# A change to a kernel

A Trainium2 kernel in Tile. Each change is traced through the code before it is run; then its result is given, and at the end why.

## The inputs

From the reference program:

~~~python
D_MODEL = 1024
BATCH = 1
SEQ = 256
DEPTH = 1
CHUNK = 64
N_HEADS_A = 4
HEAD_DIM_A = 64
WIDTH_A = N_HEADS_A * 2 * HEAD_DIM_A
Q_BLOCK = 128
N_HEADS_B = 8
HEAD_DIM_B = 64
WIDTH_B = N_HEADS_B * HEAD_DIM_B
N_PREV_CHUNKS = 8
REL_CLIP = 128
IN_COLS = 3 * WIDTH_A + 3 * WIDTH_B + 2 * D_MODEL
N_EXPERTS = 32
TOP_K = 4
D_FF = 1024
SWIGLU_ALPHA = 1.702
SWIGLU_LIMIT = 7.0
EXPERT_BLOCK = 128
DEEPNORM_ALPHA = (2 * DEPTH) ** 0.25
DEEPNORM_BETA = (8 * DEPTH) ** -0.25
LN_EPS = 1e-5
DEPTH_2 = 2
CONV_DIM = D_MODEL // 2
CONV_WIDTH = 3
HG_HEADS = 4
HG_DK = 128
HG_DV = (D_MODEL // 2) // HG_HEADS
HG_FDIM = HG_HEADS * HG_DK
HG_WIDTH = HG_HEADS * HG_DV
SB_HEADS = 16
SB_HEAD_DIM = D_MODEL // SB_HEADS
SB_WIDTH = SB_HEADS * SB_HEAD_DIM
D_FF_2 = 4 * D_MODEL
N_EVEN = (DEPTH_2 + 1) // 2
N_ODD = DEPTH_2 // 2
AB_IN = 3 * CONV_DIM + 2 * HG_FDIM + 2 * HG_WIDTH
AB_MIX = CONV_DIM + HG_WIDTH
EPS = 1e-6
_drawn_inputs = setup_inputs
def setup_inputs(seed=0):
    out = dict(first_inputs(seed))
    for name, value in second_inputs(seed + 1).items():
        if name != "x":
            out[name + "_2"] = value
    return out
def setup_inputs(seed=0):
    import zlib
    import numpy as np
    out = dict(_drawn_inputs(seed))
    spreads = {}
    factors = {'b_gate': 8.0,
     'lambda_q1': 24.707,
     'lambda_k1': 3.845,
     'lambda_q2': 4.682,
     'lambda_k2': 6.963,
     'subln_w': 5.234,
     'rel_bias': 8.0,
     'w_branch_b': 2.9,
     'b_router': 8.0,
     'b_exp_in': 8.0,
     'b_exp_out': 8.0,
     'norm_mix_2': 4.687,
     'norm_mlp_2': 23.16,
     'hg_norm_2': 64.0,
     'lb_logits_2': 7.597,
     'q_norm_2': 200.0,
     'k_norm_2': 200.0,
     'w_qkv_2': 8.0,
     'w_out_c_2': 8.0}
    for name, (base, spread) in spreads.items():
        noise = np.random.default_rng([zlib.crc32(name.encode()), seed]).standard_normal(out[name].shape)
        drawn = base * np.exp(spread * noise) if base else spread * noise
        out[name] = __import__('jax').numpy.asarray(drawn.astype(out[name].dtype))
    for name, factor in factors.items():
        out[name] = (out[name] * factor).astype(out[name].dtype)
    return out
~~~

## The kernel

This version passes the check below. Parts that the changes do not touch are left out, as marked.

~~~python
import math
from contextlib import ExitStack, contextmanager
import concourse.bass as bass
import concourse.tile as tile
from concourse import mybir
from concourse.bass import ds
from concourse._compat import with_exitstack
F32 = mybir.dt.float32
F32R = mybir.dt.float32r
I32 = mybir.dt.int32
U32 = mybir.dt.uint32
AF = mybir.ActivationFunctionType
ALU = mybir.AluOpType
AX = mybir.AxisListType
ET = mybir.EngineType
D = 1024
NE = 32
CAP = 64
ALPHA = 2.0 ** 0.25
LAM_INIT = 0.8 - 0.6 * math.exp(0.0)
NEG = -1.0e30
class Fill:
    def __init__(self):
        self.q = []
        self.rate = 1.0
        self.due = 0.0
    def add(self, g):
        self.q.append(g)
    def tick(self):
        self.due += self.rate
        while self.due >= 1.0:
            self.due -= 1.0
            self.one()
    def one(self):
        while self.q:
            try:
                next(self.q[0])
                return True
            except StopIteration:
                self.q.pop(0)
        return False
    def drain(self):
        while self.one():
            pass
        self.due = 0.0
class Spare:
    def __init__(self, first, second):
        self.first, self.second = first, second
    def __getitem__(self, key):
        _, r, c = key
        if r == 0:
            return self.first[:, c]
        q = c.start // 1024
        return self.second[q][:, c.start - 1024 * q:c.stop - 1024 * q]
# ... lines 55 to 61 left out
):
    nc = tc.nc
    V, S, G, T = nc.vector, nc.scalar, nc.gpsimd, nc.tensor
    PSUM = bass.MemoryType.PSUM
    const = ctx.enter_context(tc.tile_pool(name="const", bufs=1))
    act = ctx.enter_context(tc.tile_pool(name="act", bufs=1))
    ring = ctx.enter_context(tc.tile_pool(name="ring", bufs=3))
    wsp = ctx.enter_context(tc.tile_pool(name="wsp", bufs=2))
    t2 = ctx.enter_context(tc.tile_pool(name="t2", bufs=8))
    accp = ctx.enter_context(tc.tile_pool(name="accp", bufs=5))
    sm = ctx.enter_context(tc.tile_pool(name="sm", bufs=10))
    pp = ctx.enter_context(tc.tile_pool(name="pp", bufs=4, space=PSUM))
    dram = ctx.enter_context(tc.tile_pool(name="dram", bufs=1, space=bass.MemoryType.DRAM))
    def bank(name="bank", tag="b"):
        return pp.tile([128, 512], F32, tag=tag, name=name)
    def tmp(name, n=512, dt=F32):
        return t2.tile([128, 512], dt, tag="t", name=name)[:, :n]
    def small(name, n=32):
        return sm.tile([128, 64], F32, tag="m", name=name)[:, :n]
    def dump(name, ap):
        if dbg is not None and name in dbg:
            nc.sync.dma_start(dbg[name], ap)
    def bc_rows(src, n):
        return bass.AP(tensor=src.tensor, offset=src.offset, ap=[[0, 128], [1, n]])
    def rows_of(src, n, w=128):
        return bass.AP(tensor=src.tensor, offset=src.offset, ap=[[w, n], [1, w]])
# ... lines 88 to 91 left out
    x_tm = act.tile([128, 2, 1024], F32, name="x_tm")
    h1 = act.tile([128, 2, 1024], F32, name="h1")
    bcs = act.tile([128, 2, 1024], F32, name="bcs")
# ... lines 95 to 98 left out
    ident = const.tile([128, 128], F32, name="ident")
# ... lines 100 to 102 left out
    def wload(src, shape_str, pool=None, parts=1, pin=False, **kw):
        s = (pool or ring).tile([128, 4096], F32, tag="w", name="w")
        n = 1
        for d in src.shape[1:]:
            n *= d
        view = s[:, 0:n].rearrange(shape_str, **kw)
        k = src.shape[1] // parts
        for i in range(parts):
            ins = nc.sync.dma_start(view[:, i * k:(i + 1) * k], src[:, i * k:(i + 1) * k])
            mark["SP"] = ins.ins
            if pin:
                tc.keep_in_program_order(ins)
        return view
    def wcols(w, c0, ncol, k0=0, kc=8, pool=None, parts=1, pin=False):
        return wload(w[k0 * 128:(k0 + kc) * 128, c0:c0 + ncol].rearrange("(k p) n -> p k n", p=128),
                     "p (k n) -> p k n", k=kc, pool=pool, parts=parts, pin=pin)
# ... lines 119 to 123 left out
    raw1, raw2, rb = [accp.tile([128, 512], F32, tag="a", name=n) for n in ("raw1", "raw2", "rb")]
# ... lines 125 to 139 left out
    zero = const.tile([128, 1], F32, name="zero")
    V.memset(zero, 0.0)
    mhalf = const.tile([128, 1], F32, name="mhalf")
    V.memset(mhalf, -0.5)
    def rsqrt(dst, src, eps, scale=1.0):
        n = dst.shape[1]
        v, y, u = small("rsq_v", n), small("rsq_y", n), small("rsq_u", n)
        V.tensor_scalar(v, src, scale, eps, op0=ALU.mult, op1=ALU.add)
        V.tensor_scalar(u.bitcast(I32), v.bitcast(I32), 1, None, op0=ALU.arith_shift_right)
        V.tensor_scalar(y.bitcast(I32), u.bitcast(I32), -1.0, 1597463007.0, op0=ALU.mult, op1=ALU.add)
        for i in range(3):
            V.tensor_tensor(u, y, y, op=ALU.mult)
            V.scalar_tensor_tensor(u, v, -0.5, u, op0=ALU.mult, op1=ALU.mult)
            V.scalar_tensor_tensor(dst if i == 2 else y, u, 1.5, y, op0=ALU.add, op1=ALU.mult)
    def rsqrt_g(dst, src, eps, scale=1.0):
        n = dst.shape[1]
        v = small("rsq_v", n)
        V.tensor_scalar(v, src, scale, eps, op0=ALU.mult, op1=ALU.add)
        mark["G"] = G.tensor_tensor(dst, v, mhalf.to_broadcast([128, n]), op=ALU.pow).ins
    def stats(src, t, mv, name):
        st = small(name + "st", 12).rearrange("p (a k) -> p a k", a=2)
        for a in range(2):
            V.bn_stats(st[:, a, :], src[:, a * 512:(a + 1) * 512])
        return V.bn_aggr(mv[:, t, :], st).ins
    def split(hi, lo, src):
        mark["S"] = S.copy(hi, src).ins
        mark["V"] = V.tensor_tensor(lo, src, hi.bitcast(F32), op=ALU.subtract).ins
        return mark["V"]
    def two(a, c):
        return a[:, c:c + 2, :].rearrange("p a t -> p (a t)")
    def fm(src, evac, name, c0=0, n=8, tag="b"):
        for c in range(c0, c0 + n, 2):
            p = bank(name, tag)
            for t in range(2):
                for cc in range(2):
                    T.transpose(p[:, cc * 256 + t * 128:cc * 256 + (t + 1) * 128], src(t, c + cc), ident)
            last = evac(c, p)
            if c == c0:
                mark["first"] = last
        return last
    def evac_affine(xh, xl, g, b, keep=None):
        def f(c, p):
            v = tmp("aff") if keep is None else two(keep, c)
            S.activation(v[:, 0:256], p[:, 0:256], AF.Identity, bias=b[:, c:c + 1], scale=g[:, c:c + 1])
            V.tensor_scalar(v[:, 256:512], p[:, 256:512], g[:, c + 1:c + 2], b[:, c + 1:c + 2],
                            op0=ALU.mult, op1=ALU.add)
            if xh is not None:
                return split(two(xh, c), two(xl, c), v)
        return f
    hold, ready, deferred = [], [], []
    def wsplit(ws, k, n0):
        if ready:
            return ready.pop(0)
        wh = wsp.tile([128, 2, 512], F32R, tag="wh", name="wh")
        wl = wsp.tile([128, 2, 512], F32R, tag="wl", name="wl")
        with ExitStack() as held:
            for ins in hold.pop(0) if hold else ():
                held.enter_context(tc.issue_after(ins))
            split(wh, wl, ws[:, k:k + 2, n0:n0 + 512])
        return wh, wl
    def gemm_a(xh, xl, wk, outs, first=True, last=True):
        n = len(wk)
        for i in range(0, n, 2):
            ws, k, n0, _ = wk[i]
# ... lines 204 to 233 left out
    def whole(ws, n0=0, ks=range(8)):
        return [(ws, k, n0, k) for k in ks]
    def gemm_wide(ah, al, tiles, outs, side=iter(()), done=lambda n, t: None, cut=False):
        for i, (ws, c) in enumerate(tiles):
            if i == len(tiles) - 1:
                gemm_tail(ah, al, ws, c, outs, first=i == 0, done=done, cut=cut)
                return
            for n in range(2):
                gemm_a(ah, al, [(ws, k, 512 * n, c + k) for k in range(4)], outs[n], first=i == 0, last=False)
            next(side, None)
            fill.drain()
    def pieces(n, t, split=True):
        return [slice(0, 256), slice(256, 512)] if split and n == 1 and t == 1 else [slice(0, 512)]
# ... lines 247 to 266 left out
    def banks(name):
        return [bank(name, "g") for _ in range(2)]
    st1 = ExitStack()
    st2 = ExitStack()
    ring2 = st2.enter_context(tc.tile_pool(name="ring2", bufs=4, reuse_waits="tile"))
    ring3 = st2.enter_context(tc.tile_pool(name="ring3", bufs=1, reuse_waits="tile"))
    p1 = st1.enter_context(tc.tile_pool(name="p1", bufs=1))
    bias_b0 = p1.tile([128, 5, 256], F32, name="bias")
    xhl = ring2.tile([128, 2, 8, 256], F32R, tag="w", name="xhl")
    ohl = ring2.tile([128, 2, 2, 4, 256], F32R, tag="w", name="ohl")
    qk = ring2.tile([128, 4096], F32, tag="w", name="qk")
    vab = ring2.tile([128, 4096], F32, tag="w", name="vab")
    wa_t1 = ring3.tile([128, 2, 4, 512], F32, tag="w", name="wa")
# ... lines 280 to 282 left out
    def bias_b(h):
        return bias_b0[:, h] if h < 5 else bias_b1[:, h - 5]
# ... lines 285 to 296 left out
    vT0 = const.tile([128, 16], F32, name="vT0")
# ... lines 298 to 303 left out
    def spread(*srcs, eng=nc.sync):
        for i, v in enumerate(srcs):
            n = 2048 // len(srcs)
            eng.dma_start(bflat[:, i * n:(i + 1) * n], bc_rows(v, n))
    slot_i = const.tile([128, 64], F32, name="slot_i")
    G.iota(slot_i, pattern=[[1, 64]], base=0, channel_multiplier=0, allow_small_or_imprecise_dtypes=True)
    def qk_block(ws, i):
        o = banks("qkp")
        end = gemm_b(xh, xl, ws, 0, o)
        for m in range(2):
            dst = two(qkT[:, i], 2 * m)
            if i % 2 == 0:
                moved = S.activation(dst, o[m], AF.Copy, scale=0.125)
            else:
                moved = S.copy(dst, o[m])
        return end, moved.ins
    def v_block(ws, dst):
        o = banks("vp")
        gemm_a(xh, xl, whole(ws), o)
        for t in range(2):
            S.copy(dst[:, t], o[t])
# ... lines 325 to 327 left out
    with tc.issue_after(first_end):
        vT = const.tile([128, 128], F32, name="vT")
# ... lines 330 to 332 left out
        abT = const.tile([128, 96], F32, name="abT")
# ... lines 334 to 337 left out
    with tc.issue_after(after_v):
# ... lines 339 to 341 left out
        extd = dram.tile([8, 384], F32, name="extd")
# ... lines 343 to 347 left out
    with tc.issue_after(after_v), tc.issue_after(after_s):
        u_lt = const.tile([128, 128], F32, name="u_lt")
        V.tensor_scalar(u_lt, jp[:, 0:128], 0.0, None, op0=ALU.is_gt)
        ones = const.tile([128, 128], F32, name="ones")
# ... lines 352 to 356 left out
    with tc.issue_after(after_v), tc.issue_after(first_move):
        lam = const.tile([128, 1], F32, name="lam")
# ... lines 359 to 364 left out
        sub8 = const.tile([128, 1], F32, name="sub8")
        V.tensor_scalar(sub8, vT[:, 100:101], 1.0 - LAM_INIT, None, op0=ALU.mult)
    rtoe = h1.rearrange("p t n -> p (t n)").rearrange("p (h k) -> p h k", h=8)
    def softmax_pair(s, ps, bias_aps, nk, l, slope=1.0):
        for c in range(2):
            V.scalar_tensor_tensor(s[:, c, :nk], bias_aps[c], slope, ps[c][:, :nk], op0=ALU.mult, op1=ALU.add)
        m = small("smx", 2)
        V.tensor_reduce(m, s[:, :, :nk], axis=AX.X, op=ALU.max)
        nm_ = small("nm", 2)
        V.tensor_scalar(nm_, m, -1.0, None, op0=ALU.mult)
        for c in range(2):
            S.activation(s[:, c, :nk], s[:, c, :nk], AF.Exp, bias=nm_[:, c:c + 1], accum_out=l[:, c:c + 1])
    def scores(a, h, t):
        nk = 128 * (t + 1)
        ps = []
        for c in range(2):
            p = bank("sc")
            T.matmul(p[:, :nk], qkT[64 * c:64 * c + 64, a, h, t * 128:(t + 1) * 128],
                     qkT[64 * c:64 * c + 64, a + 1, h, 0:nk], start=True, stop=True)
            ps.append(p)
        return nk, ps
    def chain_a():
        ss = [small("ss", 4) for _ in range(2)]
        units = [(t, h) for t in range(2) for h in range(4)]
        held = {}
# ... lines 390 to 402 left out
        def second(u):
            t, h = u
            s = held.pop(u)
            p = bank("aT")
            for kt in range(t + 1):
                T.transpose(p[:, kt * 128:(kt + 1) * 128], s[:, 0, kt * 128:(kt + 1) * 128], ident)
            aT = tmp("aT", 256)
            S.copy(aT[:, :128 * (t + 1)], p[:, :128 * (t + 1)])
            held[u] = s, aT
        def third(u):
            t, h = u
            s, aT = held.pop(u)
            o = bank("oa")
            for kt in range(t + 1):
                T.matmul(o[:, 0:128], aT[:, kt * 128:(kt + 1) * 128], vA[:, kt, h * 128:(h + 1) * 128],
                         start=kt == 0, stop=kt == t)
            V.tensor_copy(oA[:, t, h * 128:(h + 1) * 128], o[:, 0:128])
            S.activation(s[:, 1, 0:128], o[:, 0:128], AF.Square, accum_out=ss[t][:, h:h + 1])
        def fin(t):
            r4 = small("r4", 4)
            rsqrt(r4, ss[t], 1e-5, 1.0 / 128.0)
            o3 = oA[:, t].rearrange("p (h d) -> p h d", h=4)
            V.tensor_tensor(o3, o3, r4[:, :, None].to_broadcast([128, 4, 128]), op=ALU.mult)
            p = bank("oaT")
            for h in range(4):
                T.transpose(p[:, h * 128:(h + 1) * 128], oA[:, t, h * 128:(h + 1) * 128], ident)
            v = tmp("oaS")
            V.tensor_scalar(v, p, sub8, None, op0=ALU.mult)
            split(ohl[:, 0, 0, :, t * 128:(t + 1) * 128], ohl[:, 0, 1, :, t * 128:(t + 1) * 128],
                  v.rearrange("p (h q) -> p h q", h=4))
        for i in range(len(units) + 2):
            if i < len(units):
                first(units[i])
                yield
            if 0 < i <= len(units):
                second(units[i - 1])
            if i > 1:
# ... lines 440 to 446 left out
    def chain_b():
        pT, held = {}, {}
        def first(j, t):
            nk, ps = scores(2, j, t)
            s = tmp("sB").rearrange("p (c k) -> p c k", c=2)
            l, r = small("l", 2), small("r", 2)
            softmax_pair(s, ps, [bias_b(2 * j + c)[:, 256 - nk:256] for c in range(2)], nk, l)
            V.reciprocal(r, l)
            for c in range(2):
                V.tensor_scalar(s[:, c, :nk], s[:, c, :nk], r[:, c:c + 1], None, op0=ALU.mult)
            held[j, t] = s
# ... lines 458 to 470 left out
        def third(j, t):
            if t:
                o = bank("ob")
                for c in range(2):
                    h = 2 * j + c
                    T.matmul(o[64 * c:64 * c + 64, 0:256], vB[:, 0, h * 64:(h + 1) * 64], pT[j][c][:, 0, :],
                             start=True, stop=False)
                    T.matmul(o[64 * c:64 * c + 64, 128:256], vB[:, 1, h * 64:(h + 1) * 64], pT[j][c][:, 1, 128:256],
                             start=False, stop=True)
                split(ohl[:, 1, 0, j, :], ohl[:, 1, 1, j, :], o[:, 0:256])
        units = [(j, t) for j in range(4) for t in range(2)]
        for i in range(len(units) + 2):
            if i < len(units):
                first(*units[i])
                yield
            if 0 < i <= len(units):
                second(*units[i - 1])
            if i > 1:
                third(*units[i - 2])
            yield
    silu_c = const.tile([128, 8], F32, name="silu_c")
    modT = [const.tile([128, 48], F32, name=f"modT{l}") for l in range(2)]
    scl = [const.tile([128, 2, 8], F32, name=f"scl{l}") for l in range(2)]
    def ada_pool(pool, kp=4):
        return [lambda i: pool.tile([128, kp, 512], F32, tag="wa", name="wa"), True, kp]
    ada_ring = [lambda i: wa_t1[:, i], True, 4]
    pending = []
    def ada(items, late=True):
# ... lines 499 to 511 left out
        def flush(h):
            if h[1] // 2 in (2, 5):
                pending.append(h)
            else:
                finish(*h)
        def load(l, j, i, pin=False):
            w = ada_ring[0](i)
            r = 128 * ada_ring[2]
            ins = nc.gpsimd.dma_start(w, ada_w_2[l, r * i:r * (i + 1), 512 * j:512 * (j + 1)]
                                      .rearrange("(k p) n -> p k n", p=128))
            if pin:
                tc.keep_in_program_order(ins)
            return w
        held, got = [], None
        for n, (l, j, tag) in enumerate(items):
            if len(held) > 2:
                flush(held.pop(0))
            if late and n == len(items) - 1:
                while held:
                    flush(held.pop(0))
                yield
            if got is None:
                got = [load(l, j, i, True) for i in range(2)]
                yield
            kp = ada_ring[2]
            acc = accp.tile([128, 512], F32, tag="a", name="adacc")
            nxt = []
            for i in range(8 // kp):
                g_ = got[i]
                G.tensor_tensor(g_, g_, silu_c[:, kp * i:kp * i + kp, None].to_broadcast([128, kp, 512]), op=ALU.mult)
                if kp == 4:
# ... lines 543 to 548 left out
                if i + 2 < 8 // kp:
                    got.append(load(l, j, i + 2))
                elif ada_ring[1] and n + 1 < len(items):
                    nxt.append(load(*items[n + 1][0:2], i + 2 - 8 // kp))
            got = nxt or None
            held.append((l, j, acc, tag))
            yield
# ... lines 556 to 558 left out
    def finish_rows(last=False):
        if last:
            late_rows.extend(gate_row(*h) for h in drain(iter(())))
        while late_rows:
            late_rows.pop(0)()
    def gate_cols(j):
        return gate[:, j // 6, 512 * (j % 2):512 * (j % 2) + 512]
    def gate_row(l, j, acc, tag):
        p = bank("ada", tag)
        g = gate_cols(j)
        keep(T.matmul(p, ones, acc, start=True, stop=True))
        return lambda: V.tensor_tensor(g, g, p, op=ALU.add)
    def drain_into(side):
        for _ in side:
            pass
    def drain(side):
        drain_into(side)
        taken = list(pending)
        pending.clear()
        return taken
# ... lines 579 to 603 left out
    rr = const.tile([128, 2, 32], F32, name="rr")
    gw = const.tile([128, 2, 32], F32, name="gw")
    cnt = const.tile([128, 32], F32, name="cnt")
    wr = const.tile([128, 8, 32], F32, name="wr")
    brt = const.tile([128, 32], F32, name="brt")
# ... lines 609 to 646 left out
    def evac_plain(c, p):
        split(two(xh, c), two(xl, c), p)
    fm(lambda t, c: mg[:, t, c * 128:(c + 1) * 128], evac_plain, "mT")
    wo = [wcols(w_out[0], 0, 1024, k0=4 * i, kc=4, pool=ring, pin=True) for i in range(2)]
    spread(ln1_g, ln1_b)
    o = [banks("wo") for _ in range(2)]
    def join(n, t):
        V.scalar_tensor_tensor(x_tm[:, t, 512 * n:512 * (n + 1)], x_tm[:, t, 512 * n:512 * (n + 1)], ALPHA, o[n][t],
                               op0=ALU.mult, op1=ALU.add)
# ... lines 656 to 658 left out
    i8 = const.tile([128, 2, 8], U32, name="i8")
    f8 = small("f8", 16).rearrange("p (t k) -> p t k", t=2)
    Mr = const.tile([128, 2, 32], F32R, name="M")
    M = Mr.bitcast(F32)
# ... lines 663 to 665 left out
    V.tensor_copy(onr, ones)
    bi = accp.tile([128, 512], F32, tag="a", name="bi")
    keep(nc.sync.dma_start(bi, b_exp_in[0].rearrange("e (q n) -> (e q) n", q=4)))
    first_acc = [(bank("pg", "g"), bank("pu", "g")) for _ in range(2)]
    def expert_bias(p, oh, q, pin=lambda i: i, halves=(0, 1)):
        for hv in halves:
            pin(T.matmul(p[64 * hv:64 * hv + 64, :], oh[:, q + hv:q + hv + 1].to_broadcast([128, 64]), bi,
                         start=True, stop=False))
    def first_bias(e, i, halves=(0, 1)):
        expert_bias(first_acc[e][i], ident[:, 4 * e:4 * e + 4], 2 * i, keep, halves)
    pl = bank("lg")
    h1T = [tmp("h1T") for _ in range(4)]
    mv = small("ln1mv", 4).rearrange("p (t k) -> p t k", t=2)
    rs = small("ln1r", 2)
    for t in range(2):
        stats(x_tm[:, t], t, mv, "ln1")
        rsqrt_g(rs[:, t:t + 1], mv[:, t, 1:2], 1e-5)
        normed = V.tensor_scalar(x_tm[:, t], x_tm[:, t], mv[:, t, 0:1], rs[:, t:t + 1], op0=ALU.subtract, op1=ALU.mult).ins
    first_bias(0, 0)
    for t in range(2):
        for hf in range(2):
            p = bank("h1T")
            for c in range(4):
                keep(T.transpose(p[:, c * 128:(c + 1) * 128], x_tm[:, t, (4 * hf + c) * 128:(4 * hf + c + 1) * 128],
                                 ident))
            if hf:
                S.copy(h1T[2 * t + 1], p)
            else:
                V.tensor_copy(h1T[2 * t], p)
        if t == 0:
            with tc.issue_after(normed):
                V.tensor_tensor(h1[:, 0], x_tm[:, 0], bcs[:, 0], op=ALU.mult)
        for k in range(8):
            keep(T.matmul(pl[:, 32 * t:32 * t + 32], h1T[2 * t + k // 4][:, (k % 4) * 128:(k % 4 + 1) * 128], wr[:, k, :], start=k == 0,
                          stop=k == 7, skip_group_check=True))
        V.tensor_tensor(lg[:, t], pl[:, 32 * t:32 * t + 32], brt, op=ALU.add)
        V.max(m8[:, t], lg[:, t])
        V.max_index(i8[:, t], m8[:, t], lg[:, t])
        V.tensor_copy(f8[:, t], i8[:, t])
        V.tensor_scalar(Mr[:, t], slot_i[:, 0:32], f8[:, t, 0:1], None, op0=ALU.is_equal)
        for j in range(1, 4):
            V.scalar_tensor_tensor(Mr[:, t], slot_i[:, 0:32], f8[:, t, j:j + 1], M[:, t],
                                   op0=ALU.is_equal, op1=ALU.add)
    with tc.issue_after(mark["G"]):
        G.tensor_tensor(h1[:, 1], x_tm[:, 1], bcs[:, 0], op=ALU.mult)
        for t in (1, 0):
            G.tensor_tensor(h1[:, t], h1[:, t], bcs[:, 1], op=ALU.add)
    dump("h1", h1)
    dump("lg", lg)
    first_bias(0, 1)
    first_bias(1, 0)
    pr = bank("rank")
    keep(T.matmul(pr[:, 0:64], ur, Mr.rearrange("p t e -> p (t e)"), start=True, stop=False, skip_group_check=True))
    keep(T.matmul(pr[:, 32:64], onr, Mr[:, 0], start=False, stop=False, skip_group_check=True))
    keep(T.matmul(pr[:, 64:96], onr, Mr[:, 0], start=False, stop=False, skip_group_check=True))
    keep(T.matmul(pr[:, 64:96], onr, Mr[:, 1], start=False, stop=True, skip_group_check=True))
    V.scalar_tensor_tensor(rr, pr[:, 0:64].rearrange("p (t e) -> p t e", t=2), 1.0, M, op0=ALU.add, op1=ALU.mult)
    V.tensor_scalar(rr, rr, -1.0, None, op0=ALU.add)
    first_bias(1, 1)
    V.tensor_copy(cnt, pr[:, 64:96])
    st1.close()
    bo = []
    def load_bo():
        for n in range(2):
            bo.append(accp.tile([128, 512], F32, tag="a", name="bo")[0:32])
            nc.gpsimd.dma_start(bo[n], b_exp_out[0, :, 512 * n:512 * (n + 1)])
    n_tile = [0]
    def w_exp(e, only2=False):
        wi = w_exp_in[0, e] if isinstance(e, int) else w_exp_in[0, ds(e, 1)].rearrange("o k n -> (o k) n")
        wo_ = w_exp_out[0, e] if isinstance(e, int) else w_exp_out[0, ds(e, 1)].rearrange("o k n -> (o k) n")
        def pick():
            if only2:
                return ring2
            m = n_tile[0]
            n_tile[0] += 1
            return (ring2, ring, ring2, ring2, ring, ring3, ring, ring2)[m % 8] if m < 119 else (
                ring, ring, ring, ring2, ring2, ring3, ring2, ring2)[(m + 1) % 8]
        def tin(i):
            return wload(wi[i * 256:(i + 1) * 256, :].rearrange("(p r) n -> p r n", r=2), "p (r n) -> p r n", r=2,
                         pool=pick(), pin=not only2 and n_tile[0] <= 8,
                         parts=2 if isinstance(e, int) and e == n_exp - 1 and i > 1 else 1)
        def tout(i):
            return wload(wo_[i * 512:(i + 1) * 512, :].rearrange("(p r) n -> p r n", r=4), "p (r n) -> p r n", r=4,
                         pool=pick(), pin=not only2 and n_tile[0] <= 8,
                         parts=4 if isinstance(e, int) and e == n_exp - 1 and i == 1 else 1)
        def spare():
            src = wi[512:768, :].rearrange("(p r) n -> p r n", r=2)
            a = x_tm.rearrange("p t n -> p (t n)")
            b = [wsp.tile([128, 1024], F32, tag="wl", name="ws") for _ in range(2)]
            keep(nc.sync.dma_start(a, src[:, 0]))
            for q in range(2):
                keep(nc.sync.dma_start(b[q], src[:, 1, 1024 * q:1024 * (q + 1)]))
            return Spare(a, b)
        if isinstance(e, int) and e == 1:
            return [lambda: tin(0), lambda: tin(1), spare, lambda: tin(3)] + [lambda i=i: tout(i) for i in range(2)]
        return [lambda i=i: tin(i) for i in range(4)] + [lambda i=i: tout(i) for i in range(2)]
    def w_all(ld):
        w = [f() for f in ld]
        return w[0:4], w[4:6]
    def gather(rank_aps, pin=lambda i: i):
        n = len(rank_aps)
        xg = wsp.tile([128, 8, 128], F32, tag="wh", name="xg")
        sel = tmp("sel", 256).rearrange("p (t s) -> p t s", t=2)
        for t in range(2):
            for a in range(n):
                mark["sel"] = V.tensor_scalar(sel[:, t, a * 64:(a + 1) * 64], slot_i, rank_aps[a][:, t:t + 1], None,
                                              op0=ALU.is_equal).ins
        w = 64 * n
        for hf in range(2):
            p = bank("xg")
            for kc in range(4):
                i, r = divmod(4 * hf + kc, 2)
                for t in range(2):
                    pin(T.matmul(p[:, kc * 128:kc * 128 + w], h1[:, t, 256 * i + r:256 * (i + 1):2], sel[:, t, 0:w],
                                 start=t == 0, stop=t == 1))
            S.copy(xg[:, 4 * hf:4 * hf + 4, 0:w], p.rearrange("p (k s) -> p k s", k=4)[:, :, 0:w])
        return xg
    def expert(xg, a, rank_ap, gate_ap, oh, tin, tout, mid=None, acc=None, sums=None):
        sd = tmp("sd", 256).rearrange("p (t s) -> p t s", t=2)
        for t in range(2):
            for d_ in range(2):
                V.tensor_scalar(sd[:, t, d_ * 64:(d_ + 1) * 64], slot_i, rank_ap[:, t:t + 1], gate_ap[:, t:t + 1],
                                op0=ALU.is_equal, op1=ALU.mult)
        p2_ = bank("sT")
        for t in range(2):
            T.transpose(p2_[:, t * 128:(t + 1) * 128], sd[:, t], ident)
        sT = tmp("sTs", 256)
        S.copy(sT, p2_[:, 0:256])
        pg_, pu_ = acc or (bank("pg", "g"), bank("pu", "g"))
        if acc is None:
            expert_bias(pg_, oh, 0)
            expert_bias(pu_, oh, 2)
        for i in range(4):
            for r in range(2):
                xs_ = xg[:, 2 * i + r, a * 64:(a + 1) * 64]
                z = i == 3 and r == 1
                for p, b0 in ((pg_, 0), (pu_, 1024)):
                    for hv in range(2):
                        up = T.matmul(p[64 * hv:64 * hv + 64, :], xs_,
                                      tin[i][:, r, b0 + hv * 512:b0 + (hv + 1) * 512], start=False, stop=z)
                if i == 0 and r == 1:
                    mark["up"] = up.ins
        last = up.ins
        if mid:
            mid()
        if sums is not None:
            with tc.issue_after(last):
                for t in range(2):
                    for j in range(2):
                        p = bank("pc", "bg"[t])
                        T.matmul(p, ident, facc[:, t, j * 512:(j + 1) * 512], start=True, stop=False)
                        sums[t, j] = p
# ... lines 818 to 830 left out
        py = bank("py")
# ... lines 832 to 863 left out
    def facc_init():
        next(ada0, None)
        with tc.issue_after(first_sel):
            for t in range(2):
                V.tensor_scalar(facc[:, t], h1[:, t], ALPHA, None, op0=ALU.mult)
    def ln2_rows():
        for i, v in enumerate((ln2_g, ln2_b)):
            for n in range(2):
                row = tmp("row")[0:1]
                nc.gpsimd.dma_start(row, rows_of(v[512 * n:512 * (n + 1)], 1, 512) if len(v.shape) == 1 else rows_of(v[0:1, 512 * n:512 * (n + 1)], 1, 512))
                p = bank("row")
                T.matmul(p, ones[0:1, :], row, start=True, stop=True)
                S.copy(x_tm[:, i, 512 * n:512 * (n + 1)], p)
    def out_bias():
        pg = bank("gT")
        for t in range(2):
            T.transpose(pg[0:32, t * 128:(t + 1) * 128], gw[:, t], ident)
        gT = tmp("gTs", 256)
        V.tensor_copy(gT[0:32], pg[0:32, 0:256])
        for t in range(2):
            for n in range(2):
                p = bank("fi")
                T.matmul(p, gT[0:32, t * 128:(t + 1) * 128], bo[n], start=True, stop=True)
                f = facc[:, t, n * 512:(n + 1) * 512]
                V.tensor_tensor(f, f, p, op=ALU.add)
    tab = const.tile([128, 2, 16], F32, name="tab")
    ti = const.tile([128, 20], I32, name="ti")
    row_f = const.tile([128, 1], F32, name="row_f")
    lbl = const.tile([128, 2, 4], F32, name="lbl")
    late = ctx.enter_context(tc.tile_pool(name="late", bufs=1, side="right"))
    u_gt = late.tile([128, 128], F32R, name="u_gt")
    zmask = late.tile([128, 128], F32R, name="zmask")
    st_m = ExitStack()
    masks = st_m.enter_context(tc.tile_pool(name="mask", bufs=1, side="right")).tile([128, 5, 128], I32, name="masks")
    def later_consts():
        G.iota(row_f, pattern=[[1, 1]], base=0, channel_multiplier=1, allow_small_or_imprecise_dtypes=True)
        nb = small("nb", 32)
        V.tensor_scalar(nb, cnt, float(CAP), None, op0=ALU.is_gt)
        for m in (2, 3):
            V.scalar_tensor_tensor(nb, cnt, float(m * CAP), nb, op0=ALU.is_gt, op1=ALU.add)
        cum = small("cum", 32)
        V.tensor_tensor_scan(cum, ones[:, 0:32], nb, 0.0, op0=ALU.mult, op1=ALU.add)
        pre = small("pre", 32)
        V.tensor_tensor(pre, cum, nb, op=ALU.subtract)
        ia = tmp("ia").rearrange("p (j e) -> p j e", j=16)
        ib = tmp("ib").rearrange("p (j e) -> p j e", j=16)
        jb = slot_i[:, 0:16, None].to_broadcast([128, 16, 32])
        V.tensor_tensor(ia, jb, pre[:, None, :].to_broadcast([128, 16, 32]), op=ALU.is_ge)
        V.tensor_tensor(ib, jb, cum[:, None, :].to_broadcast([128, 16, 32]), op=ALU.is_lt)
        V.tensor_tensor(ia, ia, ib, op=ALU.mult)
        V.tensor_tensor(ib, ia, slot_i[:, None, 0:32].to_broadcast([128, 16, 32]), op=ALU.mult)
        V.tensor_reduce(tab[:, 0], ib, axis=AX.X, op=ALU.add)
        V.tensor_tensor(ib, ia, pre[:, None, :].to_broadcast([128, 16, 32]), op=ALU.mult)
        V.tensor_reduce(tab[:, 1], ib, axis=AX.X, op=ALU.add)
        V.tensor_tensor(tab[:, 1], slot_i[:, 0:16], tab[:, 1], op=ALU.subtract)
        V.tensor_scalar(tab[:, 1], tab[:, 1], 1.0, float(CAP), op0=ALU.add, op1=ALU.mult)
        V.tensor_copy(ti[:, 0:16], tab[:, 0])
        V.tensor_copy(ti[:, 16:17], cum[:, 31:32])
        jp2 = tmp("jp2", 128, I32)
        G.iota(jp2, pattern=[[1, 128]], base=0, channel_multiplier=-1)
        V.tensor_scalar(u_gt, jp2, 0.0, None, op0=ALU.is_lt)
        V.tensor_scalar(zmask, jp2, 0.0, NEG, op0=ALU.is_le, op1=ALU.mult)
        col = tmp("col", 128, I32)
        G.iota(col, pattern=[[1, 128]], base=0, channel_multiplier=0)
        row_i = small("row_i", 1).bitcast(I32)
        G.iota(row_i, pattern=[[1, 1]], base=0, channel_multiplier=1)
        for i, sh in enumerate((4, 3, 2, 1, 0)):
            ci, ri = tmp("ci", 128, I32), small("ri", 1).bitcast(I32)
            V.tensor_scalar(ci, col, sh, None, op0=ALU.arith_shift_right)
            V.tensor_scalar(ri, row_i, sh, None, op0=ALU.arith_shift_right)
            rf = small("rf", 1)
            V.tensor_copy(rf, ri)
            V.tensor_scalar(masks[:, i, :], ci, rf, None, op0=ALU.is_equal)
        for i in range(4):
            V.tensor_tensor(masks[:, i, :], masks[:, i, :], masks[:, i + 1, :], op=ALU.subtract)
            V.tensor_tensor(masks[:, i, :], masks[:, i, :], u_lt, op=ALU.mult)
        lb = small("lb", 12).rearrange("p (a c) -> p a c", a=3)
        lmx = small("lmx", 4)
        lt = vT[:, 88:100].rearrange("p (a c) -> p a c", a=3)
        V.tensor_tensor(lmx, lt[:, 0], lt[:, 1], op=ALU.max)
        V.tensor_tensor(lmx, lmx, lt[:, 2], op=ALU.max)
        V.tensor_tensor(lb, lt, lmx[:, None, :].to_broadcast([128, 3, 4]), op=ALU.subtract)
        S.activation(lb, lb, AF.Exp)
        lsum = small("lsum", 4)
        V.tensor_tensor(lsum, lb[:, 0], lb[:, 1], op=ALU.add)
        V.tensor_tensor(lsum, lsum, lb[:, 2], op=ALU.add)
        V.reciprocal(lsum, lsum)
        V.tensor_tensor(lbl[:, 0], lb[:, 0], lsum, op=ALU.mult)
        V.tensor_scalar(lbl[:, 1], lbl[:, 0], -1.0, 1.0, op0=ALU.mult, op1=ALU.add)
    sums, xg1 = {}, []
    def after_first():
        with tc.issue_after(mark["up"]):
            xg1.append(gather([rr[:, :, 1]]))
        facc_init()
    def pairs_of(e0, e1, xg, got=None):
        for e in range(e0, e1, 2):
            nxt = None
            for a in range(2):
                ee = e + a
                ld = w_exp(ee)
                if got is not None:
                    w = got + [f() for f in ld[3:]]
                    got = None
                    tin, tout = w[0:4], w[4:6]
                else:
                    tin, tout = w_all(ld)
                if ee == 1:
                    xg = xg1.pop()
                expert(xg, a if e else 0, rr[:, :, ee], gw[:, :, ee], ident[:, 4 * ee:4 * ee + 4], tin, tout,
                       {0: after_first, 2: load_bo, 4: ln2_rows, 6: out_bias}.get(ee), first_acc[ee] if ee < 2 else None,
                       sums if ee == n_exp - 1 else None)
                if a == 0 and e + 2 < n_exp:
                    with tc.issue_after(mark["up"]):
                        nxt = gather([rr[:, :, e + 2 + b] for b in range(2)])
            xg = nxt
            if e == 0:
                later_consts()
        return xg
    xg = pairs_of(0, 20, xg)
    got = [f() for f in w_exp(20)[0:3]]
    with tc.issue_after(mark["SP"]):
        n_over = nc.values_load(ti[0:1, 16:17], min_val=0, max_val=15)
    with tc.For_i(0, n_over, 1) as it:
        eo = nc.values_load(ti[0:1, ds(it, 1)], engines=(ET.SP,), min_val=0, max_val=NE - 1)
        cur = small("cur", 2)
        V.tensor_copy(cur, tab[:, :, ds(it, 1)].rearrange("p a o -> p (a o)"))
        oh = small("oh", 32)
        V.tensor_scalar(oh, slot_i[:, 0:32], cur[:, 0:1], None, op0=ALU.is_equal)
        e4, ohc = small("e4", 4), small("ohc", 4)
        V.tensor_scalar(e4[:, 0:1], cur[:, 0:1], 4.0, None, op0=ALU.mult)
        V.tensor_scalar(e4, slot_i[:, 0:4], e4[:, 0:1], None, op0=ALU.add)
        V.tensor_scalar(ohc, e4, row_f, None, op0=ALU.is_equal)
        sel2 = small("sel2", 64).rearrange("p (t e) -> p t e", t=2)
        rk, gk = small("rk", 2), small("gk", 2)
        for src, dst in ((rr, rk), (gw, gk)):
            V.tensor_tensor(sel2, src, oh[:, None, :].to_broadcast([128, 2, 32]), op=ALU.mult)
            V.tensor_reduce(dst, sel2, axis=AX.X, op=ALU.add)
        V.tensor_scalar(rk, rk, cur[:, 1:2], None, op0=ALU.subtract)
        xo = gather([rk])
        tin, tout = w_all(w_exp(eo, only2=True))
        expert(xo, 0, rk, gk, ohc, tin, tout)
    pairs_of(20, n_exp, xg, got)
    w_ahead = [wcols(w_in_ab_2[0], 2048, 512), wcols(w_in_ab_2[0], 1536, 512), wcols(w_in_ab_2[0], 2560, 512)]
    dump("facc", facc)
    st2.close()
    xr = facc
    st3 = ExitStack()
    p3 = st3.enter_context(tc.tile_pool(name="p3", bufs=1, reuse_waits="tile"))
    xhl = p3.tile([128, 2, 8, 256], F32R, name="xhl3")
    xh, xl = xhl[:, 0], xhl[:, 1]
    def norm_fm(l, i, ws, side, tag="b", rtag="g", order=((0, 0), (0, 1), (1, 0), (1, 1)),
                early=False):
        ss = small("nss", 6).rearrange("p (t n) -> p t n", t=2)
        rs, v = small("nrs", 2), small("nv", 2)
        ps = [bank("nT", tag) for _ in range(4)]
        pb, rb = bank("rb", rtag), tmp("rb", 256)
        sp = [[wsp.tile([128, 2, 512], F32R, tag=w, name=w) for w in ("wh", "wl")] for _ in range(2)]
        ready.extend(sp)
        gates = drain(iter(()))
        rows = []
        if early:
            for q in range(2):
                keep(S.copy(sp[q][0], ws[:, 2 * q:2 * q + 2, 0:512]))
            rows.append(gate_row(*gates.pop(0)))
        for n, t in order:
            if (n, t) == order[2] and not early:
                keep(S.copy(sp[0][0], ws[:, 0:2, 0:512]))
            for cs in pieces(n, t, not early):
                cols = slice(n * 512 + cs.start, n * 512 + cs.stop)
                q = n + (cs.start > 0)
                keep(S.activation(h1[:, t, cols], xr[:, t, cols], AF.Square, scale=1.0 / 32.0,
                                  accum_out=ss[:, t, q:q + 1]))
        if not early:
            keep(S.copy(sp[1][0], ws[:, 2:4, 0:512]))
        for n, t in order:
            for c in range(4 * n, 4 * n + 4):
                keep(T.transpose(ps[c // 2][:, (c % 2) * 256 + t * 128:(c % 2) * 256 + (t + 1) * 128],
                                 xr[:, t, c * 128:(c + 1) * 128], ident))
        for t in range(2):
            nv = V.scalar_tensor_tensor(v[:, t:t + 1], ss[:, t, 0:1], 1e-6, ss[:, t, 1:2], op0=ALU.add, op1=ALU.add)
            if t == 1 and not early:
                nv = V.tensor_tensor(v[:, t:t + 1], v[:, t:t + 1], ss[:, t, 2:3], op=ALU.add)
            last = G.tensor_tensor(rs[:, t:t + 1], v[:, t:t + 1], mhalf, op=ALU.pow)
            half = slice(128 * t, 128 * (t + 1))
            keep(T.matmul(pb[:, half], rs[:, t:t + 1].to_broadcast([128, 128]), ident, start=t == 0, stop=t == 1,
                          skip_group_check=True))
        S.copy(rb, pb[:, 0:256])
        for g in gates:
            rows.append(gate_row(*g))
        with tc.issue_after(nv.ins):
            V.tensor_tensor(sp[0][1], ws[:, 0:2, 0:512], sp[0][0].bitcast(F32), op=ALU.subtract)
        with tc.issue_after(last.ins):
            last = G.tensor_tensor(sp[1][1], ws[:, 2:4, 0:512], sp[1][0].bitcast(F32), op=ALU.subtract)
        with tc.issue_after(last.ins):
            for l_, i_ in {(0, 0): ((0, 0), (0, 1)), (0, 1): ((1, 0),), (1, 0): ((1, 1),)}.get((l, i), ()):
# ... lines 1059 to 1061 left out
        def col(a, c):
            return a[:, c:c + 1]
# ... lines 1064 to 1072 left out
    def resid(o, t, n, i, store=False):
        for cs in pieces(n, t):
            cols = slice(512 * n + cs.start, 512 * n + cs.stop)
            y = tmp("res")[:, 0:cs.stop - cs.start]
            V.tensor_tensor(y, o[:, cs], gate[:, i, cols], op=ALU.mult)
            xa = xr[:, t, cols]
            mark["x"] = V.tensor_tensor(xa, xa, y, op=ALU.add).ins
            if store:
                nc.sync.dma_start(out[0, t * 128:(t + 1) * 128, cols], xa)
    def mlp(l, last, w_first, items, then=lambda side: None):
        with tc.tile_pool(name="pm", bufs=2, reuse_waits="tile") as pm, tc.tile_pool(name="ram", bufs=2, reuse_waits="tile") as ram:
            ada_ring[:] = ada_pool(ram)
            acc = [[bank("acc") for _ in range(2)] for _ in range(2)]
            def up(f):
# ... lines 1087 to 1091 left out
                hh = pm.tile([128, 2, 4, 256], F32R, tag="hh", name="hh")
# ... lines 1093 to 1114 left out
    p4 = st.enter_context(tc.tile_pool(name="p4", bufs=1, reuse_waits="tile"))
    hq, hk, hb, hE, hM = [p4.tile([128, 4, 256], F32, name=f"fq{i}") for i in range(5)]
    yhl = p4.tile([128, 2, 8, 256], F32R, name="yhl")
    yh, yl = yhl[:, 0], yhl[:, 1]
    vv, sg_ = h1[:, 0].rearrange("p (t n) -> p t n", t=2), h1[:, 1].rearrange("p (t n) -> p t n", t=2)
    AT = p4.tile([128, 2, 4, 128], F32, name="AT")
    A01 = p4.tile([128, 4, 128], F32, name="A01")
    uu = p4.tile([128, 4, 258], F32, name="uu")
    cvs = [p4.tile([128, 512], F32, name=f"cv{m}") for m in range(2)]
    mv = small("ln2mv", 4).rearrange("p (t k) -> p t k", t=2)
    rs = small("ln2r", 2)
    def centre(t):
        for n in range(2):
            cols = slice(512 * n, 512 * (n + 1))
            V.scalar_tensor_tensor(xr[:, t, cols], sums[t, n], mv[:, t, 0:1], x_tm[:, 0, cols], op0=ALU.subtract,
                                   op1=ALU.mult)
# ... lines 1131 to 1144 left out
    ada_ring[:] = ada_pool(st.enter_context(tc.tile_pool(name="ra4", bufs=2, reuse_waits="tile")))
# ... lines 1146 to 1167 left out
    def flat(a):
        return a.rearrange("p h t -> p (h t)")
    def pairs(t, lhs, rhs):
        p = bank("lv")
        for h in range(4):
            T.matmul(p[:, h * 128:(h + 1) * 128], lhs[:, h, t * 128:(t + 1) * 128],
                     rhs[:, h, t * 128:(t + 1) * 128], start=True, stop=True)
        return p.rearrange("p (h t) -> p h t", h=4)
    def upper(a, sz):
        return a.rearrange("p (n s) -> p n s", s=sz)[:, :, sz // 2:]
# ... lines 1178 to 1254 left out
    def hg_cols(c0, name, w=None, wide=False):
        w = wcols(w_in_ab_2[0], c0, 512) if w is None else w
        o = banks(name)
        if wide:
            gemm_a(xh, xl, whole(w), o)
        else:
            gemm_b(xh, xl, w, 0, o)
        return o
# ... lines 1263 to 1297 left out
    def proj_out(l, ah, al, w, order, side):
        tiles = [(wcols(w, 0, 1024, k0=4 * i, kc=4), 4 * i) for i in order]
        o = [banks("po") for _ in range(2)]
        gemm_wide(ah, al, tiles, o, side, lambda n, t: resid(o[n][t], t, n, 0), cut=True)
        dump(f"xm{l}", xr)
        w_first = wcols(mlp_w1_2[l], 0, 512)
        norm_fm(l, 1, w_first, side)
        return w_first
    def second_norm(side):
        dump("x_l0", xr)
        w = [wcols(w_qkv_2[0], 1024 * i, 512) for i in range(2)]
        norm_fm(1, 0, w[0], side, "g", "b")
        return w
# ... lines 1311 to 1315 left out
    p5 = st.enter_context(tc.tile_pool(name="p5", bufs=1, reuse_waits="tile"))
    vv = h1
    qk5 = p5.tile([128, 2, 2, 512], F32, name="qk5")
    qkT5 = p5.tile([128, 2, 8, 256], F32, name="qkT5")
    ohl5 = p5.tile([128, 2, 8, 256], F32R, name="ohl5")
    io = st_m.enter_context(tc.tile_pool(name="io", bufs=1, side="right")).tile([128, 2, 128], F32R, name="io")
# ... lines 1322 to 1324 left out
    zp = st.enter_context(tc.tile_pool(name="zp", bufs=2, reuse_waits="tile"))
    ada_ring[:] = ada_pool(st.enter_context(tc.tile_pool(name="ra5", bufs=2)), 2)
    ada1 = ada([(1, j, "g" if j > 9 else "b") for j in (7, 8, 9, 10, 11)])
    next(ada1, None)
    def qk_half(i, hf):
        wq = wcols(w_qkv_2[0], 1024 * i + 512 * hf, 512) if hf else w_first[i]
        o = banks("qk5")
        gemm_a(xh, xl, whole(wq), o)
        finish_rows(i == 0 and hf == 1)
        def evac():
            for t in range(2):
                S.copy(qk5[:, i, t], o[t])
                sq = tmp("sq")
                S.activation(sq, o[t], AF.Square)
                V.tensor_reduce(ss5[hf][:, i, t], sq.rearrange("p (h d) -> p h d", h=8), axis=AX.X, op=ALU.add)
        deferred.append(evac)
    def v_half(hf):
        wv = wcols(w_qkv_2[0], 2048 + 512 * hf, 512)
        o = banks("v5")
        gemm_a(xh, xl, whole(wv), o)
        for t in range(2):
            S.copy(vv[:, t, 512 * hf:512 * (hf + 1)], o[t])
    ss5 = [small("ss5", 32).rearrange("p (i t h) -> p i t h", i=2, t=2) for _ in range(2)]
    def chain_s(hf):
# ... lines 1349 to 1360 left out
            def ev(c, p, i=i):
                V.tensor_scalar(two(qkT5[:, i], 4 * hf + c), p, vT[:, 101 + i:102 + i],
                                0.125 if i == 0 else 1.0, op0=ALU.mult, op1=ALU.mult)
            fm(lambda t, c, i=i: qk5[:, i, t, c * 128:(c + 1) * 128], ev, "qkT5", n=4)
            yield
        held = {}
        def first(c):
            Z = zp.tile([128, 2, 384], F32, tag="Z", name="Z")
            E = zp.tile([128, 2, 384], F32, tag="E", name="E")
            L = zp.tile([128, 2, 384], F32, tag="L", name="L")
# ... lines 1371 to 1387 left out
            Lh, Ll = [zp.tile([128, 2, 384], F32R, tag=n[0], name=n) for n in ("Eh", "Ll")]
            split(Lh, Ll, L)
            held[c] = Z, (Lh, Ll)
        def second(c):
            Z, Ls = held[c]
            p0, p1 = [bank("pl").rearrange("p (a k) -> p a k", a=2) for _ in range(2)]
            p1 = p1[:, :, 0:128]
            for i, l in enumerate(Ls):
                T.matmul(p0, u_gt, l[:, :, 0:256], start=i == 0, stop=False, skip_group_check=True)
                T.matmul(p0[:, :, 128:256], ones_r, l[:, :, 256:384], start=False, stop=i == 1, skip_group_check=True)
                T.matmul(p1, u_gt, l[:, :, 256:384], start=i == 0, stop=i == 1, skip_group_check=True)
            V.tensor_tensor(Z[:, :, 0:256], Z[:, :, 0:256], p0, op=ALU.subtract)
            V.tensor_tensor(Z[:, :, 256:384], Z[:, :, 256:384], p1, op=ALU.subtract)
            S.activation(Z, Z, AF.Exp)
        def third(c):
            Z, _ = held.pop(c)
            po = bank("po5")
            for a in range(2):
                h = 2 * c + a
                T.matmul(po[64 * a:64 * a + 64, 0:256], vv[:, 0, h * 64:(h + 1) * 64], Z[:, a, 0:256],
                         start=True, stop=False)
                T.matmul(po[64 * a:64 * a + 64, 128:256], vv[:, 1, h * 64:(h + 1) * 64], Z[:, a, 256:384],
                         start=False, stop=True)
            split(ohl5[:, 0, c], ohl5[:, 1, c], po[:, 0:256])
# ... lines 1412 to 1441 left out
_INS = ['x', 'ln_in_g', 'ln_in_b', 'w_in', 'b_gate', 'lambda_q1', 'lambda_k1', 'lambda_q2', 'lambda_k2',
# ... lines 1443 to 1446 left out
_OUTS = [((1, 256, 1024), 'float32')]
def kernel(**inputs):
# ... lines 1449 to 1455 left out
    for name in _INS:
        a = _np.ascontiguousarray(inputs[name])
        arrays[f"in_{name}_dram"] = a
        args.append(nc.dram_tensor(f"in_{name}_dram", a.shape, _mybir.dt.from_np(a.dtype), kind="ExternalInput").ap())
    for i, (shape, dtype) in enumerate(_OUTS):
        dt = _mybir.dt.from_np(_np.dtype(dtype))
        args.append(nc.dram_tensor(f"out_{i}_dram", shape, dt, kind="ExternalOutput").ap())
# ... lines 1463 to 1467 left out
~~~

## The check

Each version is built for the chip and then run in the instruction-level simulator with its race detector on. The run must end, and the outputs must be finite and agree with the reference within bounds. A version can fail by a data race, a semaphore race, a deadlock, NaN or inf, wrong values, a read of memory that it has not written, or a refusal by the build. The simulator fills memory that was never written with NaN and refuses most reads of bytes that still belong to an earlier tile. Tile gives a tile its slot at its first write; tiles of one tag take their slots in the order in which the code first writes them, while other ready work may be reordered; a deadlock over slots is found when the kernel is built.

## Change 1, to the kernel above

~~~diff
--- before.py
+++ after.py
@@ -962,7 +962,7 @@
                 ee = e + a
                 ld = w_exp(ee)
                 if got is not None:
-                    w = got + [f() for f in ld[3:]]
+                    w = got + [f() for f in ld[len(got):]]
                     got = None
                     tin, tout = w[0:4], w[4:6]
                 else:
@@ -980,7 +980,7 @@
                 later_consts()
         return xg
     xg = pairs_of(0, 20, xg)
-    got = [f() for f in w_exp(20)[0:3]]
+    got = [f() for f in w_exp(20)[0:5]]
     with tc.issue_after(mark["SP"]):
         n_over = nc.values_load(ti[0:1, 16:17], min_val=0, max_val=15)
     with tc.For_i(0, n_over, 1) as it:
~~~

### Trace

1. Hunk one: in `pairs_of`, `ld[3:]` becomes `ld[len(got):]`, which changes only how many closures run when `got` is passed in. Hunk two: `w_exp(20)[0:3]` becomes `[0:5]`, so five tiles of expert 20 are requested before `tc.For_i`. Touched: tag "w" of `ring` (3), `ring2` (4) and `ring3` (1), `n_tile`, `mark["SP"]`, and the SP load order. No PSUM bank or shape is touched.

2. List lengths. `w_exp(20)` returns four `tin` and two `tout`. The five in `got` are tin0..tin3 and tout0; `ld[5:]` adds tout1. `w` has six entries, `w[0:4]` are the tins and `w[4:6]` the touts. The second `w_exp(20)`, inside `pairs_of`, only builds closures; `n_tile` moves in `pick()`, at the call. No tile is loaded twice or skipped.

3. Pools. Expert 0 picks m = 0..5. Expert 1 picks five times, since `spare` does not call `pick()`: m = 6..10. Experts 2..19 take 108 picks, m = 11..118. Expert 20 starts at m = 119 and uses `[(m + 1) % 8]`: 119, 120, 121 go to `ring`; 122 (tin3) and 123 (tout0) to `ring2`; 124 (tout1) to `ring3`. The pools match those of the old code. What moved is that 122 and 123 now hold `ring2` slots across the loop.

4. Can the five preloads get slots? Expert 19 is m = 113..118: ring, ring2, ring2, ring, ring3, ring. Its ring tiles 113, 116, 118 precede 119..121, as before. The last `ring2` tiles before 122 are 111, 112 (expert 18) and 114, 115 (expert 19). All have readers before the loop, so 122 and 123 wait on nothing that comes later. `mark["SP"]` is now the DMA of m = 123, and the `values_load` behind it on SP depends on no later instruction.

5. Does the loop starve? `pick()` with `only2=True` always returns `ring2`, six tiles per trip, now with two free slots instead of four. First trip: tin0 and tin1 load; tin2 waits for tin0's last matmul. `expert` runs `for i in range(4)` in order, reading only `tin[i]`, so tin0 releases after i = 0. tin2 takes that slot, tin3 takes tin1's, tout0 takes tin2's, tout1 takes tin3's. The up matmuls need `xo` and banks, none of which waits on a later SP load. The down-projection lines are left out; even if both touts must be live together, two slots hold them once the tins are done. A middle trip and the last one repeat this, the touts being released by the trip's own readers.

6. Would the third loop tile be tied to the slot of 122 by rotation, which is released only after the loop? That would be a deadlock. Strict rotation is tested against the printed code: `sm` has 10 buffers of tag "m". In `chain_a`, `ss[0]` is written by four `third` calls and read only in `fin(0)`. Meanwhile each `softmax_pair` takes `smx` and `nm`, and `chain_a`'s `first` also takes `l` and `r`, so more than 10 small tiles can pass while `ss[0]` lives. Slots come from whichever are free, so tin2 takes tin0's slot.

7. Can a tag be both held across this loop and allocated inside it? `xg = pairs_of(0, 20, xg)` returns the gather for experts 20 and 21, a "wh" tile of `wsp` (2 buffers), read after the loop; `xo = gather([rk])` allocates "wh" inside. The mixture already exists with one free slot.

8. Data and ordering. Preloaded 122 and 123 are read by `expert` for ee = 20 under `tin[3]` and `tout[0]`, each after its own DMA. The loop's DMAs land in other slots and are ordered by tile releases. The Trainium skill's DMA page says a full completion increment means the data has landed; each wait here is generated per access, including for loads still in flight at loop entry. Nothing new shares an increment by hand.

9. After the loop, m = 124 takes `ring3`, last used by 117; 125 and 126 take `ring2` slots freed by the loop. SBUF size is unchanged.

10. Weighing: indices and pools are consistent. The riskiest new access is the loop's tin2 load with two slots held, closed by `for i in range(4)` releasing tin0 before tin2 is needed. The likely cost is less overlap inside the overflow loop. The forecast is a pass, with a slot deadlock as the residual risk.

Verdict before the run: it passes the check (chance of passing: 83 in 100).

### Result

The version deadlocked.

~~~text
DeadlockException: Deadlock detected!
Tile w_4860 (needed by I-4797, BassTileLoopBlock from kernel.py::986) is waiting for a slot of tag 'w' (without tag= or offset=, a tile's tag is its name) of pool 'ring2' (bufs=4); only 2 of that tag's slots are held (by w_4779, w_4781), but this control-flow block can't start until as many are free as its body uses.
Tile w_5092 (needed by I-5093, InstDMACopy from kernel.py::111) is waiting for a slot of tag 'w' (without tag= or offset=, a tile's tag is its name) of pool 'ring' (bufs=3); all of that tag's slots are held by w_4773, w_4775, w_4777.
Tile w_5196 (needed by I-5197, InstDMACopy from kernel.py::111) is waiting for a slot of tag 'w' (without tag= or offset=, a tile's tag is its name) of pool 'ring3' (bufs=1); all of that tag's slots are held by w_4966.
If the tiles on a line above must be live at the same time, raise bufs= for their tag or give some of them another tag.
  line 1463, in kernel: with _tile.TileContext(nc) as tc:
~~~

## Trying a fix

The first line says the loop block needs more free `ring2` slots than it has: `bufs=4`, with two held by w_4779 and w_4781. From `pick()`, m = 119, 120 and 121 take `ring`, and m = 122 and 123, which `[0:5]` newly loads before the loop, take `ring2`. Both are read only by expert 20 after the loop. The body requests six `ring2` tiles, so it needs all four slots free before it starts; step 5 counted reuse within a trip instead. The `ring` and `ring3` lines name tiles written after the loop, stuck behind it. A repair must keep the preloads and the body in disjoint pools. Five preloads fit exactly in `ring2` plus `ring3`, leaving the three slots of `ring` to the body. Raising `bufs=` would cost another 16 KiB per partition a slot.

~~~diff
--- before.py
+++ after.py
@@ -736,9 +736,9 @@
         def pick():
             if only2:
-                return ring2
+                return ring
             m = n_tile[0]
             n_tile[0] += 1
             return (ring2, ring, ring2, ring2, ring, ring3, ring, ring2)[m % 8] if m < 119 else (
-                ring, ring, ring, ring2, ring2, ring3, ring2, ring2)[(m + 1) % 8]
+                ring2, ring2, ring2, ring2, ring3, ring, ring, ring)[(m + 1) % 8]
         def tin(i):
             return wload(wi[i * 256:(i + 1) * 256, :].rearrange("(p r) n -> p r n", r=2), "p (r n) -> p r n", r=2,
~~~

Preloads 119 to 122 take `ring2` and 123 takes `ring3`, whose former tiles 111, 112, 114, 115 and 117 are read before the loop. `ring` then holds only 113, 116 and 118, also read before it, so the body can start. Its six tiles pass through three slots as each `tin[i]` is released. The risk is a left-out down-projection order, or `w_ahead`, which now waits for the last three tiles of expert 31. Both have earlier readers, and space is unchanged. Chance of passing: 86 in 100.

The patched version passed the check.

The run confirms that five preloads in `ring2` and `ring3` leave the loop block the `ring` slots it needs; the patched version was not run on a chip. For the check, the patch cures the fault and keeps all five preloads. It gives up one rotating slot in the loop body, three instead of four, and lets `w_ahead` load only once expert 31's last three tiles are released. Neither the changed return in `pick()` nor the changed table was tested alone. The try's "A repair must keep the preloads and the body in disjoint pools" is stricter than the rule: a pool may be shared while its free slots cover what the body uses of it. The forecast's worry over the left-out down-projection lines did not come true.

## Why change 1 failed

A control-flow block over a pool starts only when as many slots of the tag are free as its body uses; the deadlock message gives this rule. The demand is not one slot per tile: in the patched version six tiles a trip pass through the three slots of `ring`. But that six tiles might also pass through two slots does not let the block start with two of four held. Before the change, `[0:3]` preloaded only m = 119, 120 and 121, all from `ring`, so no `ring2` slot was held across the loop.

On a chip. The build stops while the instructions are being ordered, so no program exists and nothing reaches a chip.

The trace in hindsight. Step 5 went wrong: "now with two free slots instead of four. First trip: tin0 and tin1 load; tin2 waits for tin0's last matmul." It assumed that the loop's tiles are given slots one by one, so that the block may start with two. The block starts as a unit. That it needs its slots free beforehand comes from the message, which states the rule but not the body's number. Six `ring2` tiles per trip against `bufs=4`, with two slots held until after the loop, could already be read from steps 3 and 5.

Step 4 checked only that the preloads get slots, not that the loop can start beside them. Step 6 asked about rotation, the wrong mechanism. Step 7 drew comfort from tag "wh", but there the body allocates one `xo` with one of two buffers free, so its demand is met; that of `ring2` is not. Step 10 repeated step 5's assumption when it called the risk of the loop's tin2 load closed. The recounts in steps 2 and 3 hold. The pool table, the `only2` branch of `pick()` and the call `pairs_of(20, n_exp, xg, got)` after the loop were all printed.

The patched version shows that the five preloads were not the fault in themselves: they fit once they share no pool with the loop body.

To carry over. When a change holds pool tiles across a Tile loop, compare the slots of each tag left free, or already held by tiles that the body itself uses, with the slots the whole loop body uses, which are at most the tag's `bufs`: the block needs that many before it starts, even if its tiles could rotate through fewer.
